# A change to a kernel

A Trainium2 kernel in Tile for eight cores. Each change is traced through the code before it is run; then its result is given, and at the end why.

## The inputs

From the reference program:

~~~python
D_MODEL = 1024
BATCH = 1
SEQ = 256
DEPTH = 2
CHUNK = 64
D_MIX = D_MODEL
D_POOL = D_MIX // 2
POOL_WINDOWS = (2, 4, 8, 16)
N_POOL_GROUPS = len(POOL_WINDOWS)
POOL_GROUP = D_POOL // N_POOL_GROUPS
D_MLSTM = D_MIX - D_POOL
N_MLSTM_HEADS = 4
MLSTM_HEAD_DIM = D_MLSTM // N_MLSTM_HEADS
CONV_WIDTH = 4
D_IN = D_POOL + 4 * D_MLSTM + 2 * N_MLSTM_HEADS
D_FF_DENSE = ((8 * D_MODEL // 3 + 127) // 128) * 128
N_EXPERTS = 8
TOP_K = 2
D_FF_EXPERT = 7 * D_MODEL // 2
N_DENSE_LAYERS = (DEPTH + 1) // 2
N_MOE_LAYERS = DEPTH // 2
ALPHA = (2 * DEPTH) ** 0.25
BETA = (8 * DEPTH) ** -0.25
LN_EPS = 1e-5
kernel_name = "hybrid_pool_mlstm_moe_deepnorm"
~~~

## The kernel

This version passes the check below. Parts that the changes do not touch are left out, as marked.

~~~python
from concourse import mybir
import concourse.bass as bass
AF = mybir.ActivationFunctionType
ALU = mybir.AluOpType
AX = mybir.AxisListType
bf = mybir.dt.bfloat16
f32 = mybir.dt.float32
i32 = mybir.dt.int32
M8 = ("core_a", "core_b", "hbm")
ALPHA = 4.0 ** 0.25
EPS = 1e-5
LNEXP = "natural_log_exp_and_others"
GROUPS = [list(range(8))]
# ... lines 14 to 23 left out
def kernel(tc, ins, outs):
    nc = tc.nc
    out = outs[0]
    V, S, G, T, SP = nc.vector, nc.scalar, nc.gpsimd, nc.tensor, nc.sync
    pid = nc.partition_id()
    hh = pid // 2
    pp = pid % 2
    NOSYNC = mybir.DependencyInfo(mybir.DependencyClass.NoSync, mybir.DependencyReason.DATA)
    SYNC = mybir.DependencyInfo(mybir.DependencyClass.Sync, mybir.DependencyReason.DATA)
    import contextlib
    es = contextlib.ExitStack()
    with es:
# ... lines 36 to 39 left out
        def ctile(shape, dt, name):
            return cp.tile(shape, dt, name=name)
        def act4(shape, dt, name):
            return ap_.tile(shape, dt, name=name, tag="act4", bufs=5)
# ... lines 44 to 50 stand in the diff
            if len(queue) >= DEPTH:
                tc.add_manual_dep(i.ins, queue[-DEPTH].ins.name, SYNC, reason="throttle")
            queue.append(i)
            return i
        x = ins["x"]
        xtok = act4([128, 2, 1024], bf, "xtok")
# ... lines 57 to 64 stand in the diff
        def win(l, col):
            return ins["w_in"][l].rearrange("(k p) f -> p k f", p=128)[:, :, bass.ds(hh * 128 + col, 128)]
# ... lines 67 to 73 left out
        def load_wout(l):
            load(E2[:, 2 + l], ins["w_out"][l].rearrange("(k p) f -> p k f", p=128))
# ... lines 76 to 92 stand in the diff
        identb = ctile([128, 128], bf, "identb")
        V.tensor_copy(identb[:], ident[:])
        ones = ctile([128, 128], f32, "ones")
        V.memset(ones[:], 1.0)
        onesd = ctile([128, 128], bf, "onesd")
        V.memset(onesd[:], 1.0 / 1024)
        onesb = ctile([128, 128], bf, "onesb")
# ... lines 100 to 102 left out
        epsc = ctile([128, 1], f32, "epsc")
# ... lines 104 to 108 left out
        tri = ctile([128, 128], f32, "tri")
        V.tensor_scalar(tri[:], dif[:, 128:256], 0.0, None, ALU.is_ge)
# ... lines 111 to 116 stand in the diff
        V.tensor_scalar(maskp[:], xd[:], 0.0, -1e30, ALU.is_lt, ALU.mult)
        w4 = ctile([128, 4], f32, "w4")
# ... lines 119 to 130 left out
            V.tensor_tensor(out=bt[:, i], in0=bt[:, i], in1=rcn[:], op=ALU.mult)
        V.tensor_scalar(xd[:], xd[:], 0.0, None, ALU.is_equal)
# ... lines 133 to 141 stand in the diff
        par = ctile([128, 160], f32, "par")
        V.tensor_copy(par[:], psP[:])
# ... lines 144 to 148 left out
        diag = ctile([128, 2, 2, 4, 128], bf, "diag")
        for l in range(2):
            for qk in range(2):
                for j in range(4):
                    V.tensor_scalar(diag[:, l, qk, j], identb[:], cw(l, j, qk), None, ALU.mult)
# ... lines 154 to 161 stand in the diff
            pt = bank([128, 8, 128], bf, "ptx")
            for k in range(8):
                T.transpose(pt[:, k], xtok[:, b, k * 128:(k + 1) * 128], identb[:])
            (V.tensor_copy if b == 0 else S.copy)(xT[:, :, b * 128:(b + 1) * 128], pt[:])
        def seq_mm(items):
# ... lines 167 to 195 stand in the diff
            for z in range(2):
# ... lines 197 to 213 stand in the diff
        V.tensor_copy(hgb[:].rearrange("p (m o) -> p m o", o=1), par[:, 0:64].rearrange("p (m c) -> p m c", c=8)[:, :, bass.ds(pid, 1)])
        def mixer(l, XT, E, ln):
            U = E2[:, l]
            gs = gsel[:, l]
            psG = bank([128, 2, 2], f32, "psG")
# ... lines 219 to 226 stand in the diff
                for k in range(8):
                    main["g"].append((psG[:, b], XT[:, k, tk(b)], gs[:, k], b == 0 and k == 0))
# ... lines 229 to 231 left out
            for b in range(2):
                for k in range(8):
                    main["v"].append((psV[:, b], XT[:, k, tk(b)], E[:, k, 256:384], b == 0 and k == 0))
            for b in range(2):
# ... lines 236 to 255 stand in the diff
                V.tensor_copy(sto[:], st[:, bass.ds(pp * 128, 128)])
                fin = lambda o, a, r: T.matmul(o, a, r, start=False, stop=True, skip_group_check=True)
                for b in range(2):
                    fin(psG[:, b], st[:, tk(b)], sc[:, 640:642])
                for z in range(2):
                    fin(psQ[:, z], sc[:, tk(z)], st[:])
                for b in range(2):
# ... lines 263 to 268 stand in the diff
                    V.tensor_tensor(out=gat[:, b], in0=psG[:, b], in1=bgsel[:, 2 * l:2 * l + 2], op=ALU.add)
# ... lines 270 to 277 stand in the diff
            psB = bank([128, 2], f32, "psB")
            T.matmul(psB[:, 0:1], tri[:], lf[:, 0:1], start=True, stop=False, skip_group_check=True)
# ... lines 280 to 285 left out
            psR = bank([128, 256], f32, "psR")
            for b in range(2):
# ... lines 288 to 317 stand in the diff
            S.activation(sg[:, 256:384], psC[:, 0, own], AF.Exp, scale=-1.0, bias=ncb[:, 2 * l:2 * l + 1])
            S.activation(sg[:], sg[:], AF.Ln, bias=1.0)
# ... lines 320 to 339 left out
            so = tmp([128, 128], f32, "so")
# ... lines 341 to 348 left out
            psN = bank([128, 129], f32, "psN")
            for i in range(2):
                T.matmul(psN[:], wt[:, i], va[:, i, 0:129], start=i == 0, stop=i == 1)
            bst = tmp([128, 6], f32, "bst")
            V.bn_stats(bst[:], psN[:, 0:128])
# ... lines 354 to 369 stand in the diff
            dT = tmp([128, 128], bf, "dT")
            S.copy(dT[:], psD[:])
# ... lines 372 to 379 left out
            with tc.collective(replica_groups=GROUPS, shared_outs=[yg[:]], sems=1) as cc:
                (rv,) = cc.sems
                cc.remote_dma_broadcast_einops(yg[:], ys[:], remote_sem=rv, repeat="R p j t -> S p R j t")
                cc.wait_inc(rv, 16, acquire=[yg[:]])
            pX = bank([128, 256], f32, "pX")
            n = 0
            for j in range(2):
                for h in range(4):
# ... lines 388 to 402 stand in the diff
        WD = wp.tile([128, 3, 1024], bf, name="WD", tag="s4")
        for z in range(4):
            load(WG[:, 2 * z:2 * z + 2], ins["wg_dense"][0].rearrange("(k p) f -> p k f", p=128)[:, 2 * z:2 * z + 2])
        for z in range(4):
            load(WU[:, 2 * z:2 * z + 2], ins["wu_dense"][0].rearrange("(k p) f -> p k f", p=128)[:, 2 * z:2 * z + 2])
# ... lines 408 to 426 stand in the diff
            p = bank([128, 2, 256], f32, "pg%d" % j)
            pg.append(p)
# ... lines 429 to 449 stand in the diff
                T.matmul(pf[d // 2][:, d % 2], WD[0:n, j, d * 128:(d + 1) * 128], at[0:n, j], start=j == 0 and d % 2 == 0, stop=j == 2 and d % 2 == 1, skip_group_check=True)
        fs = act4([128, 8, 256], bf, "fs")
# ... lines 452 to 454 left out
        with tc.collective(replica_groups=GROUPS, shared_outs=[fr[:]], sems=1) as cc:
            (rv,) = cc.sems
            cc.remote_dma_broadcast_einops(fr[:], fs[:], remote_sem=rv, rearrange="R p S t -> S p R t")
            cc.wait_inc(rv, 16, acquire=[fr[:]])
        pa = bank([128, 256], f32, "pa")
# ... lines 460 to 477 stand in the diff
        for j in range(7):
            a = wp.tile([128, 8, 512], bf, name="cg%d" % j, tag=slots[3 * j])
# ... lines 480 to 483 left out
            for t, nm in ((a, "wg_exp"), (u, "wu_exp")):
                for z in range(4):
# ... lines 486 to 528 stand in the diff
        RT = act4([128, 8, 148], f32, "RT")
        with tc.collective(replica_groups=GROUPS, shared_outs=[RT[:]], sems=1) as cc:
            (rv,) = cc.sems
            cc.remote_dma_broadcast_einops(RT[:], rt[:], remote_sem=rv, repeat="R p f -> S p R f")
            cc.wait_inc(rv, 16, acquire=[RT[:]])
        tot = tmp([128, 2, 10], f32, "tot")
# ... lines 535 to 538 left out
        V.tensor_tensor(out=vr[:], in0=mu[:], in1=mu[:], op=ALU.mult)
# ... lines 540 to 553 left out
        V.tensor_tensor(out=sel[:], in0=lo[:, :, 0], in1=mx[:, :, 1], op=ALU.is_ge)
# ... lines 555 to 564 left out
        cnts = tmp([1, 2], i32, "cnts")
# ... lines 566 to 569 left out
        PB = tmp([128, 2, 256], bf, "PB", "nm")
        hT_tok = act4([128, 2, 1024], bf, "hT_tok")
# ... lines 572 to 576 left out
        V.tensor_tensor(out=dl[:], in0=lo[:, :, 0], in1=mx[:, :, 0], op=ALU.subtract)
        S.activation(cwt[:], dl[:], AF.Exp)
        V.tensor_tensor(out=dl[:], in0=mx[:, :, 1], in1=mx[:, :, 0], op=ALU.subtract)
# ... lines 580 to 582 left out
        V.tensor_tensor(out=cwt[:], in0=cwt[:], in1=dl[:], op=ALU.mult)
        V.tensor_tensor(out=cwt[:], in0=cwt[:], in1=sel[:], op=ALU.mult)
        n_reg = T.value_load(cnts[0:1, 0:1], min_val=1, max_val=256)
        w_reg = T.value_load(cnts[0:1, 1:2], min_val=1, max_val=512)
# ... lines 587 to 595 stand in the diff
                    T.matmul(pgt[:, z], hT_tok[:, b, k * 128:(k + 1) * 128], PB[:, b], start=z == 0 and b == 0, stop=z == 1 and b == 1, skip_group_check=True)
            for z in range(2):
                k = k2 * 2 + z
                if z == 0:
                    V.tensor_scalar(heT[:, k], pgt[:, z], pcol(0, 1, k), pcol(1, 1, k), ALU.mult, ALU.add)
# ... lines 601 to 672 stand in the diff
                    S.activation(os_[:, b, dh * 512:(dh + 1) * 512], pv, AF.Copy, scale=cwt[:, b:b + 1])
        orv = act4([128, 2, 1024], bf, "orv")
        with tc.collective(replica_groups=GROUPS, shared_outs=[orv[:]], sems=1) as cc:
            (rv,) = cc.sems
            cc.remote_dma_broadcast_einops(orv[:], os_[:], remote_sem=rv, rearrange="R (S q) b f -> S (R q) b f")
            cc.wait_inc(rv, 16, acquire=[orv[:]])
        pfi = yps[0][0]
        for dq in range(4):
            for b in range(2):
                T.matmul(pfi[dq * 32:(dq + 1) * 32, 0:256], selB[:, b], orv[:, b, dq * 256:(dq + 1) * 256], start=b == 0, stop=b == 1, skip_group_check=True)
        rf = tmp([128, 256], f32, "rf", "mean")
        st = tmp([128, 2], f32, "stf")
        V.scalar_tensor_tensor(rf[:], pfi[:, 0:256], 1.0, hres[:], ALU.mult, ALU.add, accum_out=st[:, 0:1])
        rq = tmp([128, 256], f32, "rq", "rstd")
        S.activation(rq[:], rf[:], AF.Square, accum_out=st[:, 1:2])
        pst = yps[0][1]
        T.matmul(pst[:, 0:2], gm[:], st[:], start=True, stop=True)
        mvf = tmp([128, 2], f32, "mvf")
        V.tensor_copy(mvf[:], pst[:, 0:2])
        vf = tmp([128, 1], f32, "vf")
        V.tensor_tensor(out=vf[:], in0=mvf[:, 0:1], in1=mvf[:, 0:1], op=ALU.mult)
        V.tensor_tensor(out=vf[:], in0=mvf[:, 1:2], in1=vf[:], op=ALU.subtract)
# ... lines 695 to 704 stand in the diff
            cc.remote_dma_broadcast_einops(oe[:], of[:], remote_sem=rv, repeat="R p f -> S p R f")
            cc.wait_inc(rv, 16, acquire=[oe[:]])
        n = 0
        for dq in range(4):
# ... lines 709 to 712 left out
~~~

## The check

Each version is built for the chip and then run in the instruction-level simulator with its race detector on. The run must end, and the outputs must be finite and agree with the reference within bounds. A version can fail by a data race, a semaphore race, a deadlock, NaN or inf, wrong values, a read of memory that it has not written, or a refusal by the build. The simulator fills memory that was never written with NaN and refuses most reads of bytes that still belong to an earlier tile. Tile gives a tile its slot at its first write; tiles of one tag take their slots in the order in which the code first writes them, while other ready work may be reordered; a deadlock over slots is found when the kernel is built. The race detector takes semaphore waits and drains, with what follows from them, as order. Queue order serves between TensorE's matmuls and transposes, except in the row-tile case below; on another engine it does not order a compute instruction's write after an earlier compute instruction's read, whatever the distance. It also counts as data races, when nothing orders them, two engines on one PSUM bank and 32-partition quadrant, reads included; two matmuls from different row tiles of one tiling mode into one bank and quadrant; and two Pool instructions in which different Q7 cores both read or both write the same 16 partitions, the cores being counted from each operand's start partition. A wait on an engine's compute instruction covers its earlier compute instructions. Most reads of SBUF or PSUM bytes last written under another tensor's name are refused, padding included.

## Change 1, to the kernel above

~~~diff
--- before.py
+++ after.py
@@ -44,7 +44,7 @@
         def tmp(shape, dt, name, tag=None, bufs=1):
             return tp.tile(shape, dt, name=name, tag=tag or name, bufs=bufs)
         S.preload_act_table_set(LNEXP)
-        DEPTH = 4
+        DEPTH = 3
         queue = []
         def load(dst, src):
             i = SP.dma_start(out=dst, in_=src)
@@ -57,8 +57,9 @@
         for b in range(2):
             load(xtok[:, b], x[0, b * 128:(b + 1) * 128, :])
         gw = ctile([128, 2, 8, 8], bf, "gw")
-        for l in range(2):
+        def load_gw(l):
             load(gw[:, l], ins["w_in"][l].rearrange("(k p) f -> p k f", p=128)[:, :, 2560:2568])
+        load_gw(0)
         E0 = wp.tile([128, 8, 512], bf, name="E0", tag="s0")
         E1 = wp.tile([128, 8, 512], bf, name="E1", tag="s1")
         E2 = wp.tile([128, 4, 8, 128], bf, name="E2", tag="e2")
@@ -76,17 +77,17 @@
         load_wout(0)
         parA = ctile([128, 128], bf, "parA")
         parB = ctile([32, 128], bf, "parB")
-        G.dma_start(out=parA[64:128], in_=ins["conv_w"][:, :, :].rearrange("l j (c p) -> (l j c) p", p=128))
-        G.dma_start(out=parB[0:16], in_=ins["conv_b"][:, :].rearrange("l (c p) -> (l c) p", p=128))
+        S.dma_start(out=parA[64:128], in_=ins["conv_w"][:, :, :].rearrange("l j (c p) -> (l j c) p", p=128))
+        S.dma_start(out=parB[0:16], in_=ins["conv_b"][:, :].rearrange("l (c p) -> (l c) p", p=128))
         bgraw = ctile([128, 16], bf, "bgraw")
-        G.dma_start(out=bgraw[:], in_=ins["b_gates"][:, :].flatten().partition_broadcast(128))
+        S.dma_start(out=bgraw[:], in_=ins["b_gates"][:, :].flatten().partition_broadcast(128))
         for i, nm in enumerate(("ln1_g", "ln1_b", "ln2_g", "ln2_b")):
-            G.dma_start(out=parA[i * 16:(i + 1) * 16], in_=ins[nm][:, :].rearrange("l (c p) -> (l c) p", p=128))
-        G.dma_start(out=parB[16:24], in_=ins["pool_scale"][:, :].rearrange("l (c p) -> (l c) p", p=128))
-        G.dma_start(out=parB[24:32], in_=ins["mlstm_g"][:, :].rearrange("l (c p) -> (l c) p", p=128))
+            S.dma_start(out=parA[i * 16:(i + 1) * 16], in_=ins[nm][:, :].rearrange("l (c p) -> (l c) p", p=128))
+        S.dma_start(out=parB[16:24], in_=ins["pool_scale"][:, :].rearrange("l (c p) -> (l c) p", p=128))
+        S.dma_start(out=parB[24:32], in_=ins["mlstm_g"][:, :].rearrange("l (c p) -> (l c) p", p=128))
         pw = ctile([128, 2, 128], bf, "pw")
         for l in range(2):
-            G.dma_start(out=pw[:, l], in_=ins["pool_w"][l, bass.ds(hh, 1)].rearrange("o c d -> (o c) d"))
+            S.dma_start(out=pw[:, l], in_=ins["pool_w"][l, bass.ds(hh, 1)].rearrange("o c d -> (o c) d"))
         ident = ctile([128, 128], f32, "ident")
         V.memset(ident[:], 1.0)
         G.affine_select(out=ident[:], in_=ident[:], pattern=[[1, 128]], compare_op=ALU.is_equal, fill=0.0, base=0, channel_multiplier=-1)
@@ -111,6 +112,8 @@
         trisb = ctile([128, 128], bf, "trisb")
         V.tensor_scalar(trisb[:], dif[:, 128:256], 0.0, None, ALU.is_gt)
         xd = tmp([128, 2, 128], f32, "xd", "scr", 2)
+        zerob = ctile([128, 512], bf, "zerob")
+        V.memset(zerob[:], 0.0)
         for i in range(2):
             V.tensor_copy(xd[:, i], dif[:, bass.ds(pp * 128 + (1 - i) * 128, 128)])
         maskp = ctile([128, 2, 128], f32, "maskp")
@@ -133,9 +136,9 @@
         band = ctile([128, 2, 128], bf, "band")
         V.tensor_tensor(out=band[:], in0=bt[:], in1=xd[:], op=ALU.subtract)
         ps = es.enter_context(contextlib.ExitStack())
-        pA = ps.enter_context(tc.psum_pool(name="psA", bufs=8))
+        pA = ps.enter_context(tc.psum_pool(name="psA", bufs=1))
         def bank(shape, dt, name):
-            return pA.tile(shape, dt, name=name, tag="b")
+            return pA.tile(shape, dt, name=name, tag="b", bufs=7)
         psP = bank([128, 160], bf, "psPar")
         T.transpose(psP[:, 0:128], parA[:], identb[:])
         T.transpose(psP[:, 128:160], parB[:], identb[0:32, 0:32])
@@ -154,8 +157,9 @@
         bgsel = ctile([128, 4], f32, "bgsel")
         V.tensor_copy(bgsel[:].rearrange("p (m o) -> p m o", o=1), bgraw[:].rearrange("p (m c) -> p m c", c=4)[:, :, bass.ds(hh, 1)])
         gsel = ctile([128, 2, 8, 2], bf, "gsel")
-        for l in range(2):
+        def sel_gates(l):
             V.tensor_copy(gsel[:, l].rearrange("p k (t o) -> p k t o", o=1), gw[:, l].rearrange("p k (t c) -> p k t c", c=4)[:, :, :, bass.ds(hh, 1)])
+        sel_gates(0)
         pcol = lambda i, l, k: par[:, i * 16 + l * 8 + k: i * 16 + l * 8 + k + 1]
         xT = act4([128, 8, 256], bf, "xT")
         for b in range(2):
@@ -167,29 +171,54 @@
             n = len(items)
             for i, (o, l, r, st) in enumerate(items):
                 T.matmul(o, l, r, start=st, stop=i == n - 1, skip_group_check=True)
-        def sums_of(R, nm):
-            sq = act4([128, 8, 256], bf, "sq" + nm)
-            V.tensor_tensor(out=sq[:, 0:5], in0=R[:, 0:5], in1=R[:, 0:5], op=ALU.mult)
-            S.activation(sq[:, 5:8], R[:, 5:8], AF.Square)
-            pm = bank([128, 2, 256], f32, "pm" + nm)
-            for i, t in enumerate((R, sq)):
-                for k in range(8):
-                    T.matmul(pm[:, i], onesd[:], t[:, k], start=i == 0 and k == 0, stop=i == 1 and k == 7, skip_group_check=True)
-            mean = tmp([128, 256], f32, "mean" + nm, "mean")
-            V.tensor_copy(mean[:], pm[:, 0])
-            m2 = tmp([128, 256], f32, "m2" + nm, "lns", 2)
-            S.activation(m2[:], pm[:, 0], AF.Square)
-            var = tmp([128, 256], f32, "var" + nm, "lns", 2)
-            V.tensor_tensor(out=var[:], in0=pm[:, 1], in1=m2[:], op=ALU.subtract)
-            V.tensor_scalar(var[:], var[:], 0.0, None, ALU.max)
-            S.activation(var[:], var[:], AF.Ln, bias=epsc[:, 0:1])
+        stc = ctile([128, 2, 2, 33], bf, "stc")
+        G.memset(stc[:], 0.0)
+        def exchange(rs, rb, nm):
+            rq = tmp([128, 256], bf, "rq" + nm, "rqb")
+            S.activation(rq[:], rb[:], AF.Square)
+            p4 = bank([128, 4], f32, "p4" + nm)
+            for b in range(2):
+                for z, t in enumerate((rb, rq)):
+                    T.matmul(p4[:, b * 2 + z:b * 2 + z + 1], t[:, b * 128:(b + 1) * 128], onesb[:, 0:1], start=b == 0 and z == 0, stop=b == 1 and z == 1, skip_group_check=True)
+            s4 = tmp([128, 4], f32, "s4" + nm)
+            V.tensor_copy(s4[:], p4[:])
+            dst = act4([128, 8, 256], bf, "R" + nm)
+            S4 = tmp([128, 8, 4], f32, "S4" + nm)
+            with tc.collective(replica_groups=GROUPS, shared_outs=[dst[:], S4[:]], sems=2) as cc:
+                rv, rw = cc.sems
+                cc.remote_dma_broadcast_einops(dst[:], rs[:], remote_sem=rv, repeat="R p t -> S p R t")
+                cc.remote_dma_broadcast_einops(S4[:], s4[:], remote_sem=rw, repeat="R p t -> S p R t")
+                cc.wait_inc(rv, 16, acquire=[dst[:]])
+                cc.wait_inc(rw, 16, acquire=[S4[:]])
+            return dst, S4
+        def stats(S4, zi, nm):
+            tot = tmp([128, 4], f32, "tot" + nm)
+            V.tensor_reduce(tot[:], S4[:].rearrange("p r s -> p s r"), axis=AX.X, op=ALU.add)
+            t4 = tot[:].rearrange("p (b s) -> p b s", s=2)
+            mean = tmp([128, 2], f32, "mc" + nm)
+            V.tensor_scalar(mean[:], t4[:, :, 0], 1.0 / 1024, None, ALU.mult)
+            var = tmp([128, 2], f32, "vc" + nm)
+            V.tensor_tensor(out=var[:], in0=mean[:], in1=mean[:], op=ALU.mult)
+            V.scalar_tensor_tensor(var[:], t4[:, :, 1], 1.0 / 1024, var[:], ALU.mult, ALU.subtract)
+            V.tensor_scalar(var[:], var[:], 0.0, EPS, ALU.max, ALU.add)
+            V.tensor_scalar(stc[:, zi, :, 0], mean[:], -1.0, None, ALU.mult)
+            S.activation(var[:], var[:], AF.Ln)
+            rcol = tmp([128, 2], f32, "rc" + nm)
+            S.activation(rcol[:], var[:], AF.Exp, scale=-0.5)
+            lastexp = S.activation(stc[:, zi, :, 32], var[:], AF.Exp, scale=0.5)
+            prs_ = bank([128, 256], f32, "prs" + nm)
+            for b in range(2):
+                T.matmul(prs_[:, b * 128:(b + 1) * 128], rcol[:, b:b + 1].to_broadcast([128, 128]), ident[:], start=b == 0, stop=b == 1, skip_group_check=True)
+            pst_ = bank([33, 256], bf, "pst" + nm)
+            for b in range(2):
+                T.transpose(pst_[:, b * 128:(b + 1) * 128], stc[:, zi, b], identb[:])
             rstd = tmp([128, 256], f32, "rstd" + nm, "rstd")
-            S.activation(rstd[:], var[:], AF.Exp, scale=-0.5)
+            V.tensor_copy(rstd[:], prs_[:])
             st = tmp([33, 256], bf, "st" + nm, "st")
-            G.memset(st[:], 0.0)
-            V.tensor_scalar(st[0:1, :], mean[0:1, :], -1.0, None, ALU.mult)
-            S.activation(st[32:33, :], var[32:33, :], AF.Exp, scale=0.5)
-            return mean, rstd, st
+            S.copy(st[:], pst_[:])
+            mr = tmp([128, 2], f32, "mr" + nm)
+            V.tensor_tensor(out=mr[:], in0=mean[:], in1=rcol[:], op=ALU.mult)
+            return rstd, rcol, st, mr, lastexp
         def gbcols(i, l, nm):
             t = tmp([128, 8, 33], bf, "gb" + nm, "gb")
             V.memset(t[:], 0.0)
@@ -197,17 +226,17 @@
                 V.tensor_copy(t[:, :, 32 * z:32 * z + 1], par[:, (i + z) * 16 + l * 8:(i + z) * 16 + l * 8 + 8].rearrange("p (k o) -> p k o", o=1))
             return t
         def fold(W, n, gb, sc, col):
-            pf = bank([33, 512], f32, "pf")
+            pf = pA.tile([33, 512], f32, name="pf", tag="f", bufs=1)
             for k in range(8):
                 T.matmul(pf[:, 0:n], gb[:, k], W[:, k], start=k == 0, stop=k == 7)
             V.tensor_copy(sc[:, col:col + n], pf[:, 0:n])
-        def scale_rows(W, i, l, eng):
-            for k in range(8):
-                eng.tensor_scalar(W[:, k], W[:, k], pcol(i, l, k), None, ALU.mult)
-        def own_norm(rown, mean, rstd, i, l, nm):
-            h = tmp([128, 256], f32, "hown" + nm, "hown", 2)
-            V.tensor_tensor(out=h[:], in0=rown[:], in1=mean[:], op=ALU.subtract)
-            V.tensor_tensor(out=h[:], in0=h[:], in1=rstd[:], op=ALU.mult)
+        def own_norm(rown, rstd, mr, i, l, nm):
+            pmr = bank([128, 256], f32, "pmr" + nm)
+            for b in range(2):
+                T.matmul(pmr[:, b * 128:(b + 1) * 128], mr[:, b:b + 1].to_broadcast([128, 128]), ident[:], start=b == 0, stop=b == 1, skip_group_check=True)
+            h = tmp([128, 256], f32, "hown" + nm, "hown", 1)
+            V.tensor_tensor(out=h[:], in0=rown[:], in1=rstd[:], op=ALU.mult)
+            V.tensor_tensor(out=h[:], in0=h[:], in1=pmr[:], op=ALU.subtract)
             V.tensor_scalar(h[:], h[:], hgb[:, i * 2 + l: i * 2 + l + 1], hgb[:, (i + 1) * 2 + l:(i + 1) * 2 + l + 1], ALU.mult, ALU.add)
             return h
         hgb = ctile([128, 8], f32, "hgb")
@@ -219,8 +248,6 @@
             psQ = bank([128, 2, 256], f32, "psQ")
             psV = bank([128, 4, 128], f32, "psV")
             psO = bank([128, 128], f32, "psO")
-            XO = tmp([128, 8, 128], bf, "XO", "aT", 2)
-            V.tensor_copy(XO[:], XT[:, :, bass.ds(pp * 128, 128)])
             tk = lambda b: slice(b * 128, (b + 1) * 128)
             main = {"g": [], "q": [], "v": [], "u": [], "o": []}
             for b in range(2):
@@ -236,20 +263,15 @@
                 for k in range(8):
                     main["u"].append((psV[:, 2 + b], XT[:, k, tk(b)], U[:, k], False))
             for k in range(8):
-                main["o"].append((psO[:], XO[:, k], E[:, k, 384:512], k == 0))
+                main["o"].append((psO[:], XT[:, k, bass.ds(pp * 128, 128)], E[:, k, 384:512], k == 0))
             if ln is None:
                 seq_mm(main["g"]); seq_mm(main["q"]); seq_mm(main["v"]); seq_mm(main["u"]); seq_mm(main["o"])
                 rcol = rco = None
             else:
-                mean, rstd, st, sc = ln
+                rstd, rcol, st, sc = ln
                 for n in "gqvuo":
                     for (o, a, r, s0) in main[n]:
                         T.matmul(o, a, r, start=s0, stop=False, skip_group_check=True)
-                pr = bank([128, 2], f32, "prc")
-                for b in range(2):
-                    T.matmul(pr[:, b:b + 1], rstd[0:1, tk(b)], ones[0:1, 0:1], start=b == 0, stop=b == 1, skip_group_check=True)
-                rcol = tmp([128, 2], f32, "rcol")
-                V.tensor_copy(rcol[:], pr[:])
                 rco = tmp([128, 1], f32, "rco")
                 V.tensor_copy(rco[:], rcol[:, bass.ds(pp, 1)])
                 sto = tmp([33, 128], bf, "sto")
@@ -263,6 +285,17 @@
                     fin(psV[:, b], st[:, tk(b)], sc[:, 256:384])
                     fin(psV[:, 2 + b], st[:, tk(b)], sc[:, 512:640])
                 fin(psO[:], sto[:], sc[:, 384:512])
+            zp = tmp([128, 2, 260], bf, "zp")
+            G.memset(zp[:, :, 0:4], 0.0)
+            for z in range(2):
+                if ln is None:
+                    (V.tensor_copy if z == 0 else S.copy)(zp[:, z, 4:260], psQ[:, z])
+                else:
+                    V.tensor_tensor(out=zp[:, z, 4:260], in0=psQ[:, z], in1=rstd[:], op=ALU.mult)
+            psC = bank([128, 2, 256], f32, "psC")
+            for z in range(2):
+                for j in range(4):
+                    T.matmul(psC[:, z], diag[:, l, z, j], zp[:, z, j + 1:j + 257], start=z == 0 and j == 0, stop=z == 1 and j == 3, skip_group_check=True)
             gat = tmp([128, 2, 2], f32, "gat")
             for b in range(2):
                 if ln is None:
@@ -270,8 +303,8 @@
                 else:
                     V.scalar_tensor_tensor(gat[:, b], psG[:, b], rcol[:, b:b + 1], bgsel[:, 2 * l:2 * l + 2], ALU.mult, ALU.add)
             e = tmp([128, 2], f32, "ge")
-            S.activation(e[:], gat[:, :, 1], AF.Abs)
-            S.activation(e[:], e[:], AF.Exp, scale=-1.0)
+            V.scalar_tensor_tensor(e[:], gat[:, :, 1], -1.0, gat[:, :, 1], ALU.mult, ALU.min)
+            S.activation(e[:], e[:], AF.Exp)
             S.activation(e[:], e[:], AF.Ln, bias=1.0)
             lf = tmp([128, 2], f32, "lf")
             V.scalar_tensor_tensor(lf[:], gat[:, :, 1], 0.0, e[:], ALU.min, ALU.subtract)
@@ -288,30 +321,21 @@
                 T.matmul(psR[:, tk(b)], acol[:, b:b + 1].to_broadcast([128, 128]), ident[:], start=b == 0, stop=b == 1, skip_group_check=True)
             mrep = tmp([128, 256], f32, "mrep")
             V.tensor_tensor_scan(mrep[:], psR[:], zeros[:], 0.0, ALU.max, ALU.max)
-            mown = tmp([128, 128], f32, "mown")
-            V.tensor_copy(mown[:], mrep[:, bass.ds(pp * 128, 128)])
+            mown = mrep[:, bass.ds(pp * 128, 128)]
             nm = tmp([128, 2, 128], f32, "nm")
             for i in range(2):
-                V.tensor_tensor(out=nm[:, i], in0=maskp[:, i], in1=mown[:], op=ALU.subtract)
+                V.tensor_tensor(out=nm[:, i], in0=maskp[:, i], in1=mown, op=ALU.subtract)
             ew = tmp([128, 2, 128], f32, "ew")
             for i in range(2):
                 S.activation(ew[:, i], nm[:, i], AF.Exp, bias=acol[:, i:i + 1])
             psM = bank([128, 1], f32, "psMc")
-            T.matmul(psM[:], mown[0:1, :], ones[0:1, 0:1], start=True, stop=True)
+            mrow = tmp([1, 128], f32, "mrow")
+            V.tensor_copy(mrow[:], mrep[0:1, bass.ds(pp * 128, 128)])
+            T.matmul(psM[:], mrow[:], ones[0:1, 0:1], start=True, stop=True)
             em = tmp([128, 1], f32, "em")
             V.tensor_tensor(out=em[:], in0=psM[:], in1=bcol[:, bass.ds(pp, 1)], op=ALU.add)
-            S.activation(em[:], em[:], AF.Exp, scale=-1.0)
-            zp = tmp([128, 2, 260], bf, "zp")
-            G.memset(zp[:, :, 0:4], 0.0)
-            for z in range(2):
-                if ln is None:
-                    (V.tensor_copy if z == 0 else S.copy)(zp[:, z, 4:260], psQ[:, z])
-                else:
-                    V.tensor_tensor(out=zp[:, z, 4:260], in0=psQ[:, z], in1=rstd[:], op=ALU.mult)
-            psC = bank([128, 2, 256], f32, "psC")
-            for z in range(2):
-                for j in range(4):
-                    T.matmul(psC[:, z], diag[:, l, z, j], zp[:, z, j + 1:j + 257], start=z == 0 and j == 0, stop=z == 1 and j == 3, skip_group_check=True)
+            V.tensor_scalar(em[:], em[:], -40.0, None, ALU.max)
+            S.activation(em[:], em[:], AF.Exp, scale=-2.0)
             sg = tmp([128, 384], f32, "sg")
             own = bass.ds(pp * 128, 128)
             S.activation(sg[:, 0:256], psC[:, 1], AF.Exp, scale=-1.0, bias=ncb[:, 2 * l + 1:2 * l + 2])
@@ -354,16 +378,17 @@
             mv = tmp([128, 2], f32, "mv")
             V.bn_aggr(mv[:], bst[:])
             dn = tmp([128, 1], f32, "dn")
-            S.activation(dn[:], psN[:, 128:129], AF.Abs)
-            V.tensor_scalar(dn[:], dn[:], em[:, 0:1], None, ALU.max)
-            V.tensor_scalar(dn[:], dn[:], dn[:, 0:1], EPS, ALU.mult, ALU.mult)
-            V.tensor_scalar(dn[:], dn[:], mv[:, 1:2], 1e-37, ALU.add, ALU.max)
+            dsq = tmp([128, 1], f32, "dsq")
+            V.tensor_copy(dsq[:], psN[:, 128:129])
+            V.tensor_scalar(dsq[:], dsq[:], dsq[:, 0:1], em[:, 0:1], ALU.mult, ALU.max)
+            V.tensor_scalar(dn[:], dsq[:], EPS, mv[:, 1:2], ALU.mult, ALU.add)
+            V.tensor_scalar(dn[:], dn[:], 1e-37, None, ALU.max)
             S.activation(dn[:], dn[:], AF.Ln)
             S.activation(dn[:], dn[:], AF.Exp, scale=-0.5)
             hn = tmp([128, 128], f32, "hnm")
-            V.tensor_scalar(hn[:], psN[:, 0:128], mv[:, 0:1], dn[:, 0:1], ALU.subtract, ALU.mult)
+            V.scalar_tensor_tensor(hn[:], psN[:, 0:128], mv[:, 0:1], so[:], ALU.subtract, ALU.mult)
             yb = tmp([128, 128], bf, "yb")
-            V.tensor_tensor(out=yb[:], in0=hn[:], in1=so[:], op=ALU.mult)
+            V.tensor_scalar(yb[:], hn[:], dn[:, 0:1], None, ALU.mult)
             psD = bank([128, 128], f32, "psD")
             for i in range(2):
                 T.matmul(psD[:], ut[:, i], band[:, i], start=i == 0, stop=i == 1)
@@ -388,15 +413,10 @@
                     T.matmul(pX[:].rearrange("p (a t) -> p a t", a=2), E2[:, 2 + l, j * 4 + h], yg[:, 2 * h:2 * h + 2, j], start=n == 0, stop=n == 7)
                     n += 1
             return pX
-        def allgather(src, nm):
-            dst = act4([128, 8, 256], bf, nm)
-            with tc.collective(replica_groups=GROUPS, shared_outs=[dst[:]], sems=1) as cc:
-                (rv,) = cc.sems
-                cc.remote_dma_broadcast_einops(dst[:], src[:], remote_sem=rv, repeat="R p t -> S p R t")
-                cc.wait_inc(rv, 16, acquire=[dst[:]])
-            return dst
         xown = tmp([128, 256], f32, "xown")
         V.tensor_copy(xown[:].rearrange("p (o t) -> p o t", o=1), xT[:, bass.ds(pid, 1), :])
+        xg = tmp([128, 256], f32, "xg")
+        V.tensor_scalar(xg[:], xown[:], ALPHA, hgb[:, 0:1], ALU.mult, ALU.mult)
         pX0 = mixer(0, xT, E0, None)
         WG = wp.tile([128, 8, 352], bf, name="WG", tag="s2")
         WU = wp.tile([128, 8, 352], bf, name="WU", tag="s3")
@@ -408,19 +428,20 @@
         for z in range(3):
             n = 128 if z < 2 else 96
             load(WD[0:n, z], ins["wd_dense"][0, z * 128:z * 128 + n, :])
+        load_gw(1)
         load_win(1, E1)
         load_wout(1)
+        r0 = tmp([128, 256], f32, "r0", "rown", 2)
+        rs = tmp([128, 256], bf, "rs0", "rs")
+        V.scalar_tensor_tensor(rs[:], pX0[:], hgb[:, 0:1], xg[:], ALU.mult, ALU.add)
+        rb = tmp([128, 256], bf, "rb0", "rb")
+        V.scalar_tensor_tensor(rb[:], xown[:], ALPHA, pX0[:], ALU.mult, ALU.add)
+        V.scalar_tensor_tensor(r0[:], xown[:], ALPHA, pX0[:], ALU.mult, ALU.add)
+        R0, S40 = exchange(rs, rb, "0")
         gb10 = gbcols(0, 0, "10")
         scf = ctile([33, 704], bf, "scf")
         fold(WG, 352, gb10, scf, 0)
         fold(WU, 352, gb10, scf, 352)
-        scale_rows(WG, 0, 0, V)
-        scale_rows(WU, 0, 0, V)
-        r0 = tmp([128, 256], f32, "r0", "rown", 2)
-        rs = tmp([128, 256], bf, "rs0")
-        V.scalar_tensor_tensor(rs[:], xown[:], ALPHA, pX0[:], ALU.mult, ALU.add)
-        V.scalar_tensor_tensor(r0[:], xown[:], ALPHA, pX0[:], ALU.mult, ALU.add)
-        R0 = allgather(rs, "R0")
         FT = [(0, 128), (128, 128), (256, 96)]
         pg = []
         for j, (f0, n) in enumerate(FT):
@@ -429,21 +450,33 @@
             for z, W in enumerate((WG, WU)):
                 for k in range(8):
                     T.matmul(p[0:n, z], W[:, k, f0:f0 + n], R0[:, k], start=z == 0 and k == 0, stop=False, skip_group_check=True)
-        mean0, rstd0, st0 = sums_of(R0, "0")
+        rstd0, _, st0, mr0, lexp = stats(S40, 0, "0")
+        pre = S.preload_act_table_set("silu_and_others")
+        tc.add_manual_dep(pre.ins, lexp.ins.name, NOSYNC, reason="table")
         for j, (f0, n) in enumerate(FT):
             for z in range(2):
                 T.matmul(pg[j][0:n, z], scf[:, z * 352 + f0:z * 352 + f0 + n], st0[:], start=False, stop=z == 1, skip_group_check=True)
         at = tmp([128, 3, 256], bf, "at")
         lastsilu = None
         for j, (f0, n) in enumerate(FT):
-            g = tmp([128, 256], f32, "fg", bufs=3)
+            g = tmp([128, 256], f32, "fg", bufs=2)
             V.tensor_tensor(out=g[0:n], in0=pg[j][0:n, 0], in1=rstd0[0:n], op=ALU.mult)
-            lastsilu = S.activation(g[0:n], g[0:n], AF.Silu)
-            V.tensor_tensor(out=g[0:n], in0=g[0:n], in1=rstd0[0:n], op=ALU.mult)
-            V.tensor_tensor(out=at[0:n, j], in0=g[0:n], in1=pg[j][0:n, 1], op=ALU.mult)
+            gs_ = tmp([128, 256], bf, "gsl", bufs=3)
+            lastsilu = S.activation(gs_[0:n], g[0:n], AF.Silu)
+            u_ = tmp([128, 256], bf, "gup", bufs=2)
+            V.tensor_tensor(out=u_[0:n], in0=pg[j][0:n, 1], in1=rstd0[0:n], op=ALU.mult)
+            V.tensor_tensor(out=at[0:n, j], in0=gs_[0:n], in1=u_[0:n], op=ALU.mult)
         pre = S.preload_act_table_set(LNEXP)
         tc.add_manual_dep(pre.ins, lastsilu.ins.name, NOSYNC, reason="table")
-        h0 = own_norm(r0, mean0, rstd0, 0, 0, "0")
+        h0 = own_norm(r0, rstd0, mr0, 0, 0, "0")
+        hg0 = tmp([128, 256], f32, "hg0", "xg")
+        V.tensor_scalar(hg0[:], h0[:], ALPHA, hgb[:, 4:5], ALU.mult, ALU.mult)
+        sel_gates(1)
+        gb20 = gbcols(2, 0, "20")
+        sci = ctile([33, 642], bf, "sci")
+        fold(E1, 512, gb20, sci, 0)
+        fold(E2[:, 1], 128, gb20, sci, 512)
+        fold(gsel[:, 1], 2, gb20, sci, 640)
         pf = [bank([128, 2, 256], f32, "pfd%d" % i) for i in range(4)]
         for j, (f0, n) in enumerate(FT):
             for d in range(8):
@@ -460,18 +493,12 @@
         for r in range(8):
             T.matmul(pa[:], identb[:], fr[:, r], start=r == 0, stop=r == 7)
         r2 = tmp([128, 256], f32, "r2", "rown", 2)
-        rs2 = tmp([128, 256], bf, "rs2")
-        V.scalar_tensor_tensor(rs2[:], h0[:], ALPHA, pa[:], ALU.mult, ALU.add)
+        rs2 = tmp([128, 256], bf, "rs2", "rs")
+        V.scalar_tensor_tensor(rs2[:], pa[:], hgb[:, 4:5], hg0[:], ALU.mult, ALU.add)
+        rb2 = tmp([128, 256], bf, "rb2", "rb")
+        V.scalar_tensor_tensor(rb2[:], h0[:], ALPHA, pa[:], ALU.mult, ALU.add)
         V.scalar_tensor_tensor(r2[:], h0[:], ALPHA, pa[:], ALU.mult, ALU.add)
-        R2 = allgather(rs2, "R2")
-        gb20 = gbcols(2, 0, "20")
-        sci = ctile([33, 642], bf, "sci")
-        fold(E1, 512, gb20, sci, 0)
-        fold(E2[:, 1], 128, gb20, sci, 512)
-        fold(gsel[:, 1], 2, gb20, sci, 640)
-        scale_rows(E1, 2, 0, V)
-        scale_rows(E2[:, 1], 2, 0, V)
-        scale_rows(gsel[:, 1], 2, 0, V)
+        R2, S42 = exchange(rs2, rb2, "2")
         CH = []
         slots = ["x%d" % i for i in range(10)] + ["s2", "s3", "s4", "s0", "s1", "e2"] + ["x%d" % i for i in range(5)]
         si = 0
@@ -486,43 +513,66 @@
                     load(t[:, 2 * z:2 * z + 2], ins[nm][0, 0].rearrange("(k p) f -> p k f", p=128)[:, 2 * z:2 * z + 2, fsl])
             for z in range(4):
                 load(d[:, z], ins["wd_exp"][0, 0, j * 512 + z * 128:j * 512 + (z + 1) * 128, :])
-        mean2, rstd2, st2 = sums_of(R2, "2")
-        x1 = own_norm(r2, mean2, rstd2, 2, 0, "2")
-        pX1 = mixer(1, R2, E1, (mean2, rstd2, st2, sci))
+        rstd2, rcol2, st2, mr2, _ = stats(S42, 1, "2")
+        pX1 = mixer(1, R2, E1, (rstd2, rcol2, st2, sci))
+        x1 = own_norm(r2, rstd2, mr2, 2, 0, "2")
         wr = ctile([128, 8, 8], bf, "wr")
         G.dma_start(out=wr[:], in_=ins["w_router"][0].rearrange("(k p) e -> p k e", p=128))
         brow = ctile([128, 8], bf, "brow")
         G.dma_start(out=brow[:], in_=ins["b_router"][0, :].partition_broadcast(128))
         lnrep = ctile([128, 4, 256], bf, "lnrep")
         for i, nm in enumerate(("ln1_g", "ln1_b", "ln2_g", "ln2_b")):
-            for q in range(4):
-                G.dma_start(out=lnrep[q * 32:(q + 1) * 32, i], in_=ins[nm][1, q * 256:(q + 1) * 256].partition_broadcast(32))
+            G.dma_start(out=lnrep[:, i], in_=ins[nm][1].rearrange("(q f) -> q f", q=4).unsqueeze(1).to_broadcast([4, 32, 256]))
         gwr = ctile([128, 2, 8, 8], f32, "gwr")
+        gws = ctile([128, 2, 8], f32, "gws")
         for z in range(2):
-            for k in range(8):
-                G.tensor_scalar(gwr[:, z, k], wr[:, k], pcol(z, 1, k), None, ALU.mult)
+            V.tensor_tensor(out=gwr[:, z], in0=wr[:], in1=par[:, z * 16 + 8:z * 16 + 16].unsqueeze(2).to_broadcast([128, 8, 8]), op=ALU.mult)
+            V.tensor_reduce(gws[:, z], gwr[:, z].rearrange("p k e -> p e k"), axis=AX.X, op=ALU.add)
         pse = bank([128, 2, 8], f32, "pse")
-        for z in range(2):
-            for k in range(8):
-                T.matmul(pse[:, z], ones[:], gwr[:, z, k], start=z == 0 and k == 0, stop=z == 1 and k == 7, skip_group_check=True)
+        T.matmul(pse[:].rearrange("p z e -> p (z e)"), ones[:], gws[:].rearrange("p z e -> p (z e)"), start=True, stop=True)
         nse = ctile([128, 8], f32, "nse")
         V.tensor_scalar(nse[:], pse[:, 0], -1.0, None, ALU.mult)
         ce = ctile([128, 8], f32, "ce")
         V.tensor_tensor(out=ce[:], in0=pse[:, 1], in1=brow[:], op=ALU.add)
-        gwo = ctile([128, 9], f32, "gwo")
+        gwo = ctile([128, 9], bf, "gwo")
         V.memset(gwo[:], 1.0)
-        V.tensor_copy(gwo[:, 0:8].rearrange("p (o e) -> p o e", o=1), gwr[:, 0, bass.ds(pid, 1), :])
+        gwf = ctile([128, 8], f32, "gwf")
+        V.tensor_copy(gwf[:].rearrange("p (o e) -> p o e", o=1), gwr[:, 0, bass.ds(pid, 1), :])
+        V.tensor_copy(gwo[:, 0:8], gwf[:])
+        gwl = ctile([128, 8], bf, "gwl")
+        V.tensor_tensor(out=gwl[:], in0=gwf[:], in1=gwo[:, 0:8], op=ALU.subtract)
+        selT = ctile([128, 2, 32], bf, "selT")
+        selB = ctile([128, 2, 32], bf, "selB")
+        s16 = ctile([128, 16], f32, "s16")
+        V.memset(selT[:], 0.0)
+        V.memset(selB[:], 0.0)
+        V.tensor_reduce(s16[:], ident[:].rearrange("p (r q) -> p q r", q=16), axis=AX.X, op=ALU.add)
+        for b in range(2):
+            V.tensor_copy(selT[:, b, b * 16:(b + 1) * 16], ident[:, bass.ds(pid * 16, 16)])
+            V.tensor_copy(selB[:, b, b * 16:(b + 1) * 16], s16[:])
+        gm = ctile([128, 128], f32, "gm")
+        V.tensor_reduce(gm[:, 0:32], ident[:].rearrange("p (r q) -> p q r", q=32), axis=AX.X, op=ALU.add)
+        V.tensor_scalar(gm[:, 0:32], gm[:, 0:32], 1.0 / 1024, None, ALU.mult)
+        for q in range(1, 4):
+            V.tensor_copy(gm[:, q * 32:(q + 1) * 32], gm[:, 0:32])
         r1 = tmp([128, 256], f32, "r1", "rown", 2)
         V.scalar_tensor_tensor(r1[:], x1[:], ALPHA, pX1[:], ALU.mult, ALU.add)
-        r1q = tmp([128, 256], f32, "r1q", "mrep")
-        S.activation(r1q[:], r1[:], AF.Square)
-        ptk = bank([128, 2, 128], f32, "ptk")
+        rb1 = tmp([128, 256], bf, "rb1", "rb")
+        V.scalar_tensor_tensor(rb1[:], x1[:], ALPHA, pX1[:], ALU.mult, ALU.add)
+        rl1 = tmp([128, 256], bf, "rl1", "rs")
+        V.tensor_tensor(out=rl1[:], in0=r1[:], in1=rb1[:], op=ALU.subtract)
+        r1q = tmp([128, 256], bf, "r1q", "rqb")
+        S.activation(r1q[:], rb1[:], AF.Square)
+        ptk = bank([128, 2, 128], bf, "ptk")
         for b in range(2):
-            T.transpose(ptk[:, b], r1[:, b * 128:(b + 1) * 128], ident[:])
+            T.transpose(ptk[:, b], rb1[:, b * 128:(b + 1) * 128], identb[:])
         pl = bank([128, 2, 10], f32, "pl")
         for b in range(2):
-            T.matmul(pl[:, b, 0:9], r1[:, b * 128:(b + 1) * 128], gwo[:], start=b == 0, stop=False, skip_group_check=True)
-            T.matmul(pl[:, b, 9:10], r1q[:, b * 128:(b + 1) * 128], ones[:, 0:1], start=False, stop=b == 1, skip_group_check=True)
+            bs = slice(b * 128, (b + 1) * 128)
+            T.matmul(pl[:, b, 0:9], rb1[:, bs], gwo[:], start=b == 0, stop=False, skip_group_check=True)
+            T.matmul(pl[:, b, 0:8], rb1[:, bs], gwl[:], start=False, stop=False, skip_group_check=True)
+            T.matmul(pl[:, b, 9:10], r1q[:, bs], onesb[:, 0:1], start=False, stop=False, skip_group_check=True)
+            T.matmul(pl[:, b, 0:9], rl1[:, bs], gwo[:], start=False, stop=b == 1, skip_group_check=True)
         rt = tmp([128, 148], f32, "rt")
         S.copy(rt[:, 0:128].bitcast(bf), ptk[:].rearrange("p b d -> p (b d)"))
         V.tensor_copy(rt[:, 128:148], pl[:].rearrange("p b s -> p (b s)"))
@@ -587,9 +637,23 @@
         shn, shw = T.shape_register(0), T.shape_register(1)
         T.move_shape([shn], [[(1, n_reg)]])
         T.move_shape([shw], [[(1, w_reg)]])
+        vw_reg = V.value_load(cnts[0:1, 1:2], min_val=1, max_val=512)
+        vhw = V.shape_register(0)
+        V.move_shape([vhw], [[(1, vw_reg)]])
+        aw_reg = S.value_load(cnts[0:1, 1:2], min_val=1, max_val=512)
+        ahw = S.shape_register(0)
+        S.move_shape([ahw], [[(1, aw_reg)]])
+        ps.close()
+        pB = es.enter_context(tc.psum_pool(name="psB", bufs=1, reuse_waits="tile"))
+        gu = [pB.tile([128, 2, 256], f32, name="gu%d" % i) for i in range(4)]
+        yps = [[pB.tile([128, 512], f32, name="yp%d%d" % (s, d)) for d in range(2)] for s in range(2)]
+        prs = yps[0][0]
+        for dq in range(4):
+            for b in range(2):
+                T.matmul(prs[dq * 32:(dq + 1) * 32, 0:256], selT[:, b], hT_tok[:, b, dq * 256:(dq + 1) * 256], start=b == 0, stop=b == 1, skip_group_check=True)
         heT = act4([128, 8, 256], bf, "heT")
         for k2 in range(4):
-            pgt = bank([128, 2, 256], f32, "pgt")
+            pgt = gu[k2]
             for z in range(2):
                 k = k2 * 2 + z
                 for b in range(2):
@@ -601,72 +665,63 @@
                 else:
                     S.activation(heT[:, k], pgt[:, z], AF.Identity, scale=pcol(0, 1, k), bias=pcol(1, 1, k))
         PT = tmp([128, 2, 256], bf, "PT", "ew")
+        ptt = yps[0][1][:].bitcast(bf)
         for st_ in range(2):
-            ptt = bank([128, 256], bf, "ptt")
-            for b in range(2):
-                T.transpose(ptt[:, b * 128:(b + 1) * 128], PB[:, b, st_ * 128:(st_ + 1) * 128], identb[:])
-            V.tensor_copy(PT[:, st_], ptt[:])
-        selT = ctile([128, 2, 32], bf, "selT")
-        selB = ctile([128, 2, 32], bf, "selB")
-        s16 = ctile([128, 16], f32, "s16")
-        V.memset(selT[:], 0.0)
-        V.memset(selB[:], 0.0)
-        V.tensor_reduce(s16[:], ident[:].rearrange("p (r q) -> p q r", q=16), axis=AX.X, op=ALU.add)
-        for b in range(2):
-            V.tensor_copy(selT[:, b, b * 16:(b + 1) * 16], ident[:, bass.ds(pid * 16, 16)])
-            V.tensor_copy(selB[:, b, b * 16:(b + 1) * 16], s16[:])
-        gm = ctile([128, 128], f32, "gm")
-        V.tensor_reduce(gm[:, 0:32], ident[:].rearrange("p (r q) -> p q r", q=32), axis=AX.X, op=ALU.add)
-        V.tensor_scalar(gm[:, 0:32], gm[:, 0:32], 1.0 / 1024, None, ALU.mult)
-        for q in range(1, 4):
-            V.tensor_copy(gm[:, q * 32:(q + 1) * 32], gm[:, 0:32])
-        prs = bank([128, 256], f32, "prs")
-        for dq in range(4):
-            for b in range(2):
-                T.matmul(prs[dq * 32:(dq + 1) * 32, :], selT[:, b], hT_tok[:, b, dq * 256:(dq + 1) * 256], start=b == 0, stop=b == 1, skip_group_check=True)
+            for b in range(2):
+                T.transpose(ptt[:, st_ * 256 + b * 128:st_ * 256 + (b + 1) * 128], PB[:, b, st_ * 128:(st_ + 1) * 128], identb[:])
+        V.tensor_copy(PT[:].rearrange("p s t -> p (s t)"), ptt[:, 0:512])
+        for d in range(2):
+            T.matmul(yps[1][d][:], zerob[:, 0:128], zerob[:], start=True, stop=True)
         hres = tmp([128, 256], f32, "hres", "xown")
-        V.tensor_tensor(out=hres[:], in0=prs[:], in1=lnrep[:, 0], op=ALU.mult)
+        V.tensor_tensor(out=hres[:], in0=prs[:, 0:256], in1=lnrep[:, 0], op=ALU.mult)
         V.tensor_tensor(out=hres[:], in0=hres[:], in1=lnrep[:, 1], op=ALU.add)
         V.tensor_scalar(hres[:], hres[:], ALPHA, None, ALU.mult)
-        ps.close()
-        pB = es.enter_context(tc.psum_pool(name="psB", bufs=1, reuse_waits="tile"))
-        gu = [pB.tile([128, 2, 256], f32, name="gu%d" % i) for i in range(4)]
-        yps = [[pB.tile([128, 512], f32, name="yp%d%d" % (s, d)) for d in range(2)] for s in range(2)]
-        for t in gu:
-            V.memset(t[:], 0.0)
-        for d in range(2):
-            V.memset(yps[1][d][:], 0.0)
-        for j in range(7):
+        pre = S.preload_act_table_set("silu_and_others")
+        yb = act4([128, 2, 1024], bf, "ybe")
+        G.memset(yb[:, 1], 0.0)
+        aTs = {}
+        def gate_up(fi):
+            j, f = fi // 4, fi % 4
             a, u, d = CH[j]
-            aT = tmp([128, 4, 256], bf, "aT", bufs=2)
-            for f in range(4):
-                fi = j * 4 + f
-                p = gu[fi % 4]
-                for z, W in enumerate((a, u)):
-                    for k in range(8):
-                        T.matmul(p[:, z].shape_from_register(shn), W[:, k, f * 128:(f + 1) * 128], heT[:, k].shape_from_register(shn),
-                                 start=z == 0 and k == 0, stop=z == 1 and k == 7, skip_group_check=True)
-                s = tmp([128, 256], f32, "ms", "fg", 3)
-                lastsilu = S.activation(s[:], p[:, 0], AF.Silu)
-                V.tensor_tensor(out=aT[:, f], in0=s[:], in1=p[:, 1], op=ALU.mult)
-            for f in range(4):
-                fi = j * 4 + f
-                for dh in range(2):
-                    T.matmul(yps[0][dh][:], aT[:, f, 0:128], d[:, f, dh * 512:(dh + 1) * 512], start=fi == 0, stop=fi == 27, skip_group_check=True)
-                    T.matmul(yps[1][dh][:].shape_from_register(shw), aT[:, f, 128:256], d[:, f, dh * 512:(dh + 1) * 512].shape_from_register(shw), start=fi == 0, stop=fi == 27, skip_group_check=True)
+            p = gu[fi % 4]
+            for z, W in enumerate((a, u)):
+                for k in range(8):
+                    T.matmul(p[:, z].shape_from_register(shn), W[:, k, f * 128:(f + 1) * 128], heT[:, k].shape_from_register(shn),
+                             start=z == 0 and k == 0, stop=z == 1 and k == 7, skip_group_check=True)
+            s = tmp([128, 256], bf, "ms", "gsl", 3)
+            act = S.activation(s[:], p[:, 0], AF.Silu)
+            aT = tmp([128, 256], bf, "aT", bufs=6)
+            V.tensor_tensor(out=aT[:], in0=s[:], in1=p[:, 1], op=ALU.mult)
+            aTs[fi] = aT
+            return act
+        def down(fi):
+            j, f = fi // 4, fi % 4
+            d = CH[j][2]
+            aT = aTs.pop(fi)
+            for dh in range(2):
+                T.matmul(yps[0][dh][:], aT[:, 0:128], d[:, f, dh * 512:(dh + 1) * 512], start=fi == 0, stop=fi == 27, skip_group_check=True)
+            for dh in range(2):
+                T.matmul(yps[1][dh][:].shape_from_register(shw), aT[:, 128:256], d[:, f, dh * 512:(dh + 1) * 512].shape_from_register(shw), start=fi == 0, stop=fi == 27, skip_group_check=True)
+        with tc.manual_schedule(engines={mybir.EngineType.PE}):
+            for fi in range(28):
+                lastsilu = gate_up(fi)
+                if fi >= 2:
+                    down(fi - 2)
+            down(26)
+            down(27)
         pre = S.preload_act_table_set(LNEXP)
         tc.add_manual_dep(pre.ins, lastsilu.ins.name, NOSYNC, reason="table")
-        yb = act4([128, 2, 1024], bf, "ybe")
-        for s in range(2):
-            for dh in range(2):
-                (V.tensor_copy if dh == 0 else S.copy)(yb[:, s, dh * 512:(dh + 1) * 512], yps[s][dh][:])
+        V.tensor_copy(yb[:, 0, 0:512], yps[0][0][:])
+        S.copy(yb[:, 0, 512:1024], yps[0][1][:])
+        V.tensor_copy(yb[:, 1, 0:512].shape_from_register(vhw), yps[1][0][:].shape_from_register(vhw))
+        S.activation(yb[:, 1, 512:1024].shape_from_register(ahw), yps[1][1][:].shape_from_register(ahw), AF.Copy)
         os_ = act4([128, 2, 1024], bf, "os")
         for b in range(2):
             for dh in range(2):
                 po = gu[b * 2 + dh]
                 pv = po[:].rearrange("p a t -> p (a t)")
-                for s in range(2):
-                    T.matmul(pv, PT[:, s, b * 128:(b + 1) * 128], yb[:, s, dh * 512:(dh + 1) * 512], start=s == 0, stop=s == 1, skip_group_check=True)
+                T.matmul(pv, PT[:, 0, b * 128:(b + 1) * 128], yb[:, 0, dh * 512:(dh + 1) * 512], start=True, stop=False, skip_group_check=True)
+                T.matmul(pv.shape_from_register(shw), PT[:, 1, b * 128:(b + 1) * 128], yb[:, 1, dh * 512:(dh + 1) * 512].shape_from_register(shw), start=False, stop=True, skip_group_check=True)
                 if dh == 0:
                     V.tensor_scalar(os_[:, b, dh * 512:(dh + 1) * 512], pv, cwt[:, b:b + 1], None, ALU.mult)
                 else:
@@ -695,10 +750,9 @@
         V.tensor_scalar(vf[:], vf[:], 0.0, None, ALU.max)
         S.activation(vf[:], vf[:], AF.Ln, bias=epsc[:, 0:1])
         S.activation(vf[:], vf[:], AF.Exp, scale=-0.5)
-        V.tensor_scalar(rf[:], rf[:], mvf[:, 0:1], vf[:, 0:1], ALU.subtract, ALU.mult)
-        V.tensor_tensor(out=rf[:], in0=rf[:], in1=lnrep[:, 2], op=ALU.mult)
+        V.scalar_tensor_tensor(rf[:], rf[:], mvf[:, 0:1], lnrep[:, 2], ALU.subtract, ALU.mult)
         of = tmp([128, 256], bf, "of")
-        V.tensor_tensor(out=of[:], in0=rf[:], in1=lnrep[:, 3], op=ALU.add)
+        V.scalar_tensor_tensor(of[:], rf[:], vf[:, 0:1], lnrep[:, 3], ALU.mult, ALU.add)
         oe = act4([128, 8, 256], bf, "oe")
         with tc.collective(replica_groups=GROUPS, shared_outs=[oe[:]], sems=1) as cc:
             (rv,) = cc.sems
~~~

### Trace

1. Hunks in order.
   - `DEPTH` 4→3; `load_gw(0)` early, `load_gw(1)` later.
   - Parameter DMAs move from G to S.
   - New `zerob`.
   - PSUM pool: tag "b" with 7 bufs, plus tag "f" with 1 for `fold`.
   - `sums_of` and `allgather` become `exchange` and `stats`, with `stc`, `p4`, `S4`, `prs_`, `pst_` and two semaphores.
   - `scale_rows` is removed; `own_norm` is rewritten with `pmr`, and `hown` has one buffer.
   - Mixer: `XO` removed, `psC` earlier, `mrow`, squared denominator.
   - Residuals `rs`/`rb` are split, with the gain folded into the sent one; dense FFN uses `gsl` and `gup`.
   - `lnrep` in one DMA per vector; router logits in bf16 halves; `selT`/`selB`/`gm` earlier.
   - Expert: `gu`/`yps` reused for the gather, no memsets, shape registers on V and S, PE under `manual_schedule`, `yb` zeroed by G.
   - Final norm is fused.

2. Parameter DMAs on S. Does any cast? Destinations are bf16. `x` and `w_in` already load through SP into bf16, so those inputs are bf16. The dtype of `b_gates` and the norm vectors is not printed. The Trainium skill's DMA page ties casts to GpSimd, so an fp32 vector would be refused; nothing printed points to one.

3. PSUM count. 7 + 1 = 8 banks, each tile at most 2 KiB: `pf` is 512 fp32 = 2048 B. Mixer first writes are psG, psQ, psV, psO, psC, psB, psR: seven. The eighth, `psM`, needs a release. psQ is released after the two `zp` writes, which come before `psC` and depend on no later bank. psG is released after `gat`, which feeds psB. No cycle in the printed lines; banks in left-out lines are not seen. Dense part: three `pg` live, plus `prs_` and `pst_`, is five. The four `pfd` then follow `at`, and V's reads of `pg` into `g` and `u_` release the `pg` tiles. `pa` is a fifth. This closes.

4. `exchange`. `p4[:, b*2+z]` is [128 tokens, 1], with K the own 128 features. `start` only at b=0, z=0 clears the bank's bits, so columns 1, 2 and 3 overwrite at their first write. After the broadcast `S4` is [128, 8, 4], and `tensor_reduce` over `p s r` gives (sum, sumsq) per b. Two semaphores, `rv` and `rw`, each have their own `wait_inc(…, 16, …)`, so no foreign increment can meet a wait. Both destinations are in `shared_outs`. `rs0`, `rs2` and `rl1` share tag "rs": a later write waits for the release of the earlier tile, which depends on all its accessors, the broadcast among them.

5. `stats`. `var` = mean², then sumsq/1024 − mean², then max 0 and + EPS. `stc` is zeroed in full by G; V writes column 0, S column 32. `T.transpose(pst_[:, …], stc[:, zi, b], identb[:])` takes [128, 33] to [33, 128], bf16 in and out, even count and contiguous, as the PSUM page needs. Row 0 is −mean and row 32 std, as `fold` expects. `rcol[:, b:b+1].to_broadcast([128, 128])` against `ident` yields rcol[n] in every row, so `rstd` is replicated per token.

6. Gain algebra. The sent `rs` is `pX0*g + x*ALPHA*g`, with `hgb[:, 0:1]` being ln1_g layer 0 (m=0) and `hgb[:, 4:5]` ln2_g layer 0 (m=4). The weights are now unscaled, so the sum of g·r·W is as before. `fold` still reads unscaled W with g and b columns. Statistics use unscaled `rb`. Every consumer of `scale_rows` output (WG, WU, E1, E2[:, 1], gsel[:, 1]) reads R0 or R2, both scaled. Consistent.

7. `own_norm`: r·rstd − mean·rstd, then gain and bias. With `hown` at one buffer, h0's last reader is the `r2` line, and x1 is written after `mixer(1, …)`; no overlap. `hg0` takes the slot of `xg`, whose only reader is `rs`.

8. Mixer changes. `min(-g, g)` = −|g|, then Exp: the same. `em` is clamped at −40, so exp(80) ≈ 5.5e34, finite. `dsq = max(n², exp(−2m))`, times EPS plus variance: the square of the old maximum. Its two pointer scalars are both fp32. `yb` is (psN − mean)·so·dn, the same product. `psO` takes a stationary operand at `bass.ds(pp * 128, 128)`: an element offset along the free dimension, legal in form.

9. Router. Columns 0–8 take rb1·gwo, columns 0–7 add rb1·gwl, column 9 takes squares, columns 0–8 add rl1·gwo. One `start` at b=0; b=1 columns have clear bits and overwrite. `ptk` is now bf16, 256 elements, matching `rt[:, 0:128].bitcast(bf)`. `gws` sums over k, then `ones` sums over partitions: the former 8-step sum.

10. `lnrep[:, i]` is [128, 256] while its source is [4, 32, 256] with a zero step in the middle. Element counts agree (32768), and row 32q+r receives block q, as the four old DMAs did. Whether the builder accepts differing ranks is not printed, and the Trainium skill does not say. A source may repeat. Left as a residual risk. The outermost 4 limits engines, which costs only speed.

11. Expert: `gu` without memset. Is a column past `n_reg` read unwritten? `pgt = gu[k2]` for k2 = 0..3 writes both z halves with all 256 columns of `PB[:, b]`, under the same tile names. The first `gate_up` overwrites columns 0..n−1, and the rest hold finite gathered values. fi=4 returns to gu[0]; its start clears the bank's bits, and z=1's first matmul overwrites. Rows of `yps` past n are finite, multiplied by zero rows of `PT`.

12. `yps`. `prs` uses columns 0:256 of yps[0][0], four column tiles, K=128, so no differing row tiles; hres reads just those. `ptt` writes 512 bf16 = 1024 B of yps[0][1], and the PT copy reads exactly them. yps[1][d] is fully written by `zerob` matmuls. At fi=0 `start` clears bits again, and Tile's same-bank tracking holds that write until `hres` and `PT` have read.

13. Width `w_reg`. `yb[:, 1]` is zeroed by G, and V and S overwrite w columns each. The last product reads w columns and accumulates over pv, whose 512 columns were written with start=True. With w=1 only column 0 is added, times zero PT rows; with 512 all. `cnts` is loaded on V and S too; Tile supplies those waits.

14. PE order: gate_up(0), gate_up(1), gate_up(2), down(0), … gate_up(27), down(25), down(26), down(27). At most three or so `aT` are live against 6; gate_up(4) needs S's and V's reads of gu[0]. Slots x0 and x1 (chunk 5) wait for chunk 0, whose readers are earlier on PE. No cycle. act4 order is heT, ybe, os, orv: early `ybe` keeps it.

15. SBUF: additions (zerob, gsl, gup, rb, rqb, xg) and removals (lns, mown, aT, fg, hown) are each near 6 KiB; the total cannot be formed. The final fusion gives (rf−mean)·g·rstd + b, the same.

16. Forecast: a pass. The riskiest new access is the read of `gu` past n_reg, closed by the full 256-column `pgt` matmuls into `gu[k2]`. What remains is a builder refusal at `lnrep` or on space, then slot order in unseen banks.

Verdict before the run: it passes the check (chance of passing: 77 in 100).

### Result

The version passed the check.

## Why change 1 passed

A near version read memory that it had not written, or went out of bounds:

~~~text
concourse.bass_interp.WorkerFailure: Worker process crashed during simulation: 1 (exit code 1), 2 (exit code 1), 3 (exit code 1), 4 (exit code 1), 5 (exit code 1), 6 (exit code 1), 7 (exit code 1), 8 (exit code 1)
Worker 1 raised RuntimeError: Attempt to read data for sbuf tensor gw_117 (id: 7) accessed memory that's uninitialized
(The other workers' errors are in this exception's `raised`, and on stderr.)
~~~

From that version to this one:

~~~diff
--- before.py
+++ after.py
@@ -158,6 +158,7 @@
         V.tensor_copy(bgsel[:].rearrange("p (m o) -> p m o", o=1), bgraw[:].rearrange("p (m c) -> p m c", c=4)[:, :, bass.ds(hh, 1)])
         gsel = ctile([128, 2, 8, 2], bf, "gsel")
-        for l in range(2):
+        def sel_gates(l):
             V.tensor_copy(gsel[:, l].rearrange("p k (t o) -> p k t o", o=1), gw[:, l].rearrange("p k (t c) -> p k t c", c=4)[:, :, :, bass.ds(hh, 1)])
+        sel_gates(0)
         pcol = lambda i, l, k: par[:, i * 16 + l * 8 + k: i * 16 + l * 8 + k + 1]
         xT = act4([128, 8, 256], bf, "xT")
@@ -471,4 +472,5 @@
         hg0 = tmp([128, 256], f32, "hg0", "xg")
         V.tensor_scalar(hg0[:], h0[:], ALPHA, hgb[:, 4:5], ALU.mult, ALU.mult)
+        sel_gates(1)
         gb20 = gbcols(2, 0, "20")
         sci = ctile([33, 642], bf, "sci")
~~~

The easiest place to break was the split of the gate-weight load. `load_gw(0)` stays at the top, but `load_gw(1)` is now issued only after the `WD` loads. The reader of those bytes is the copy from `gw[:, l]` into `gsel[:, l]`.

The near version kept `for l in range(2):` at the old place, so its `l == 1` trip read `gw[:, 1]` before any line had written it. The message names that tensor: "sbuf tensor gw_117 ... accessed memory that's uninitialized". The half is not named, but `load_gw(0)` fills `gw[:, 0]` ahead of the copy, so only `gw[:, 1]` was unwritten there.

Here `sel_gates(0)` reads only `gw[:, 0]`. `sel_gates(1)` stands after `load_gw(1)` and before its first consumers, `fold(gsel[:, 1], 2, gb20, sci, 640)` and `mixer(1, ...)`. Tile records dependencies in the order of the code, so it makes a read wait for a write that precedes it there; a write that comes later cannot serve the read. The rule that a read of unwritten memory is refused comes from the check and the message. The kernel before the change was protected by loading both layers in one loop ahead of the copy.

On a chip. No chip run of this version is shown, and a pass in the simulator leaves that open.

The trace in hindsight. The trace nevertheless never reached the deciding place: step 1 lists "`load_gw(0)` early, `load_gw(1)` later", yet no later step asks who writes `gw[:, 1]` before it is read, and `sel_gates` is not named at all. Step 6 follows `gsel[:, 1]` only for its scaling.

Step 3's bank count omits `pmr0`; one more bank still fits the seven. Step 11's "zero rows of `PT`" rests on left-out lines that fill `PB`. The pass settles the doubts of steps 2, 10 and 15: no cast was refused, the `lnrep` DMA builds, and the space suffices.

To carry over. When a load of one slice is moved later in a Tile kernel, find every read of that slice and check that it now follows the load in code order, including reads inside a loop over all slices.
